# A change to a kernel

A Trainium2 kernel in raw Bass. Each change is traced through the code before it is run; then its result is given, and at the end why.

## The inputs

From the reference program:

~~~python
D_MODEL = 1024
BATCH = 1
SEQ = 256
DEPTH = 2
N_META = 16
A_HEADS = 8
A_HEAD_DIM = 64
KV_LATENT = 128
IDX_HEADS = 8
IDX_DIM = 64
TOPK_MAX = 256
Q_BLOCK = 128
R_HEADS = 4
R_QK_DIM = 64
R_V_DIM = 128
R_CHUNK = 128
ROPE_BASE = 10000.0
N_EXPERTS = 64
N_GROUPS = 8
TOP_GROUPS = 4
TOP_K = 8
D_EXPERT = 256
D_SHARED = 256
ROUTE_SCALE = 2.5
MOE_BLOCK = 128
DN_ALPHA = (2 * DEPTH) ** 0.25
DN_BETA = (8 * DEPTH) ** -0.25
EPS = 1e-6
IN_COLS = (A_HEADS * A_HEAD_DIM, KV_LATENT, IDX_HEADS * IDX_DIM, IDX_DIM, IDX_HEADS,
           R_HEADS * R_QK_DIM, R_HEADS * R_QK_DIM, R_HEADS * R_V_DIM, R_HEADS * R_V_DIM)
D_IN = sum(IN_COLS)
SPLIT_POINTS = tuple(int(v) for v in np.cumsum(IN_COLS)[:-1])
V_COL_START = SPLIT_POINTS[6]
V_COL_END = SPLIT_POINTS[7]
MIX_WIDTH = A_HEADS * A_HEAD_DIM + R_HEADS * R_V_DIM
kernel_name = "hymba_dsa_retnet_deepnorm_moe"
_drawn_inputs = setup_inputs
def setup_inputs(seed: int = 0) -> dict:
    key = jax.random.key(seed)
    ks = jax.random.split(key, 24)
    L = DEPTH
    def nrm(k, shape, scale):
        return jax.random.normal(k, shape, jnp.float32) * scale
    x = nrm(ks[0], (BATCH, SEQ, D_MODEL), 1.0)
    meta_tokens = nrm(ks[1], (N_META, D_MODEL), 1.0)
    w_in = nrm(ks[2], (L, D_MODEL, D_IN), D_MODEL ** -0.5)
    w_in = w_in.at[:, :, V_COL_START:V_COL_END].multiply(DN_BETA)
    w_uk = nrm(ks[3], (L, A_HEADS, A_HEAD_DIM, KV_LATENT), KV_LATENT ** -0.5)
    w_uv = nrm(ks[4], (L, A_HEADS, KV_LATENT, A_HEAD_DIM), KV_LATENT ** -0.5 * DN_BETA)
    kv_norm_w = 1.0 + nrm(ks[5], (L, KV_LATENT), 0.02)
    ret_norm_w = 1.0 + nrm(ks[6], (L, R_HEADS * R_V_DIM), 0.02)
    w_o = nrm(ks[7], (L, MIX_WIDTH, D_MODEL), MIX_WIDTH ** -0.5 * DN_BETA)
    ln1_g = 1.0 + nrm(ks[8], (L, D_MODEL), 0.02)
    ln1_b = nrm(ks[9], (L, D_MODEL), 0.02)
    w_router = nrm(ks[10], (L, D_MODEL, N_EXPERTS), D_MODEL ** -0.5)
    router_bias = nrm(ks[11], (L, N_EXPERTS), 0.01)
    w_gate = nrm(ks[12], (L, N_EXPERTS, D_MODEL, D_EXPERT), D_MODEL ** -0.5)
    w_up = nrm(ks[13], (L, N_EXPERTS, D_MODEL, D_EXPERT), D_MODEL ** -0.5)
    w_down = nrm(ks[14], (L, N_EXPERTS, D_EXPERT, D_MODEL), D_EXPERT ** -0.5 * DN_BETA)
    ws_gate = nrm(ks[15], (L, D_MODEL, D_SHARED), D_MODEL ** -0.5)
    ws_up = nrm(ks[16], (L, D_MODEL, D_SHARED), D_MODEL ** -0.5)
    ws_down = nrm(ks[17], (L, D_SHARED, D_MODEL), D_SHARED ** -0.5 * DN_BETA)
    ln2_g = 1.0 + nrm(ks[18], (L, D_MODEL), 0.02)
    ln2_b = nrm(ks[19], (L, D_MODEL), 0.02)
    return {"x": x, "meta_tokens": meta_tokens, "w_in": w_in, "w_uk": w_uk, "w_uv": w_uv,
            "kv_norm_w": kv_norm_w, "ret_norm_w": ret_norm_w, "w_o": w_o,
            "ln1_g": ln1_g, "ln1_b": ln1_b, "w_router": w_router, "router_bias": router_bias,
            "w_gate": w_gate, "w_up": w_up, "w_down": w_down,
            "ws_gate": ws_gate, "ws_up": ws_up, "ws_down": ws_down,
            "ln2_g": ln2_g, "ln2_b": ln2_b}
def setup_inputs(seed=0):
    import zlib
    import numpy as np
    out = dict(_drawn_inputs(seed))
    spreads = {}
    factors = {'kv_norm_w': 8.0, 'ret_norm_w': 3.068}
    for name, (base, spread) in spreads.items():
        noise = np.random.default_rng([zlib.crc32(name.encode()), seed]).standard_normal(out[name].shape)
        drawn = base * np.exp(spread * noise) if base else spread * noise
        out[name] = __import__('jax').numpy.asarray(drawn.astype(out[name].dtype))
    for name, factor in factors.items():
        out[name] = (out[name] * factor).astype(out[name].dtype)
    return out
~~~

## The kernel

This version passes the check below. Parts that the changes do not touch are left out, as marked.

~~~python
from contextlib import ExitStack
import numpy as np
import concourse.bass as bass
from concourse import mybir
F32 = mybir.dt.float32
I32 = mybir.dt.int32
ALU = mybir.AluOpType
ACT = mybir.ActivationFunctionType
AX = mybir.AxisListType.X
D = 1024
SEQ = 256
DEPTH = 2
META = 16
T = META + SEQ
A_HEADS, A_DIM, LAT = 8, 64, 128
I_HEADS = 8
N_SEL = min(256, SEQ // 4)
R_HEADS, R_QK, R_V = 4, 64, 128
E, GROUPS, TOP_GROUPS = 64, 8, 4
F = 256
EPS = 1e-6
ALPHA = (2 * DEPTH) ** 0.25
ROUTE_SCALE = 2.5
# ... lines 24 to 31 stand in the diff
ROW = QUARTER + E
XG = 4 * ROW
FAR = 4096.0
NEG = -1e30
TAKEN = -3e38
V, KEY, QI, QA, QK, G = range(6)
IN_COLS = [(1736, 2248), None, (640, 1152), (0, 512), (1224, 1736), (2248, 2760)]
KEY_PARTS = [(512, 640, 0), (1152, 1224, 128)]
KEY_W = 200
QUERIES = [[0, 1, 2], [1, 2]]
FIRST = [0, META]
def tally(rows):
    at, tables = 0, []
    for names in rows:
        t = {}
        for name in names:
            at += 1
            t[name] = at
# ... lines 50 to 68 left out
TURNED = dict(zip(EVENTS, tally([[(n, half) for n in TURN_ORDER[e] for half in range(1 if n == 0 else 2)] for e in EVENTS])))
# ... lines 70 to 80 left out
OUT_BANKS = [(7,), (2, 3), (0, 1)]
SUM_BANKS = [(4,), (0, 1), (2, 3)]
# ... lines 83 to 96 left out
LATENT = [[(0, [0])] + [(g + 1, list(range(1 + 4 * g, 5 + 4 * g))) for g in range(4)],
          [(g + 1, list(range(4 * g, 4 * g + 4))) for g in range(4)]]
LATENT_BASE = [0, 5]
CONSTS = [("ident", 128), ("ones", 128), ("alpha", 128), ("cos", 96), ("sin", 96), ("decay", 4 * DEC), ("decay0", T),
          ("causal", 144 + 272), ("causal0", 16), ("iota_t", T), ("tri", 64), ("half", 8), ("quarter", 1)]
N_CONST = sum(n for _, n in CONSTS)
def shape_constants():
    p = np.arange(128)
    c = {"ident": np.eye(128), "ones": np.ones((128, 128)), "alpha": ALPHA * np.eye(128)}
    half = R_QK // 2
    inv = (np.float32(10000.0) ** (-np.arange(half, dtype=np.float32) / np.float32(half))).astype(np.float32)
    cos, sin = np.zeros((128, 3, half)), np.zeros((128, 3, half))
    for n, (t0, w) in enumerate(CHUNKS):
# ... lines 110 to 115 left out
    c["decay"] = np.concatenate([f[:, cols] for f in fall for cols in (slice(0, 256), slice(0, 128))], axis=1)
    c["decay0"] = np.concatenate([np.where(np.arange(32)[:, None] < META, f[0:32], 0.0) for f in fall], axis=0)
# ... lines 118 to 120 left out
    c["iota_t"] = np.tile(np.arange(T) - FAR, (128, 1))
    c["tri"] = np.tile((np.arange(8)[None, :] < np.arange(8)[:, None]).reshape(1, 64), (128, 1))
    c["half"] = np.stack([(p // 32 == b) & (p // 64 == e) for b in range(4) for e in range(2)], axis=1)
    c["quarter"] = (4 * FAR + p // 32)[:, None]
    return np.concatenate([np.asarray(c[n], np.float64) for n, _ in CONSTS], axis=1).astype(np.float32)
def decoder_kernel(nc, a, out):
    ctx = ExitStack()
    with ctx:
# ... lines 129 to 134 left out
        bank = [ctx.enter_context(nc.psum_tensor(f"bank{i}", [128, 512], F32)) for i in range(8)]
# ... lines 136 to 169 left out
        def carve(sizes):
            at, views = 0, {}
            for name, n in sizes:
                views[name] = region[:, at:at + n]
                at += n
            assert at <= REGION, at
            return views
        mx = carve([("qa", 4 * T), ("qi", 4 * T), ("kw", T), ("kd", T), ("ckvF", T), ("spare", 1360), ("ckv", 3 * 128),
# ... lines 178 to 190 left out
        sg_tmp = mx["rl"][:, 0:512]
        qkT = mx["qk"].rearrange("p (b t) -> p b t", t=T)
        latT = mx["lat"].rearrange("p (h t) -> p h t", t=T)
        masks = {1: mx["mask"][:, 0:144], 2: mx["mask"][:, 144:416]}
        work = mx["work"]
        mixT = [qaT[:, b, :] for b in range(4)] + [qkT[:, b, :] for b in range(4)]
        pT = region[:, 1088:4160].rearrange("p (g j q) -> p g j q", g=2, j=3)
        decayed = region[:, 2624:4160].rearrange("p (h n) -> p h n", h=4)
        decayed0 = region[:, 1088:1088 + T]
# ... lines 200 to 211 stand in the diff
        xgT = mo["xgT"].rearrange("p (b k s) -> p b k s", b=2, k=KC)
        y_sb = mo["y"].rearrange("p (b n) -> p b n", b=2)
        selg = mo["selg"].rearrange("p (b t) -> p b t", b=2)
        gates = mo["gates"].rearrange("p (c e) -> p c e", c=3)
        rows3 = {n: mo[n].rearrange("p (c e) -> p c e", c=3)
                 for n in ("score", "biased", "best2", "grp", "rank", "picked", "chosen", "tmp")}
        cube = {n: mo[n].rearrange("p (c g e) -> p c g e", c=3, g=8) for n in ("best2", "gt", "eq", "biased")}
        hidden = [mo["hid0"], mo["selg"][:, 0:F], mo["selg"][:, F:2 * F]]
        hsT = mo["hsT"].rearrange("p (j t) -> p j t", j=2)
        wsd = mx["lat"][:, 0:2048].rearrange("p (j n) -> p j n", j=2)
        wsgu = region[:, 2 * XG:2 * XG + 4096].rearrange("p (k n) -> p k n", k=KC)
        rank_i = sb("rank_i", [128, 4 * PAIRS], I32)
        count_i = sb("count_i", [1, 1], I32)
        k, at = {}, 0
        for name, n in CONSTS:
            k[name] = const[:, at:at + n]
            at += n
# ... lines 229 to 317 left out
        left_ready = sem("left_ready")
        list_step = per_layer("list_step")
        quads_ready = per_layer("quads_ready")
# ... lines 321 to 365 left out
        def meta_quads(b, cols, rows=META):
            return [bank[b][32 * q:32 * q + rows, 0:cols] for q in range(4)]
        block = ctx.enter_context(nc.Block())
        @block.sync
        def _(sp):
# ... lines 371 to 373 left out
            def load_key(l):
                for c0, c1, at in KEY_PARTS:
                    src = w_in_v[l:l + 1, :, :, c0:c1].rearrange("l p k n -> (l p) k n")
                    sp.dma_start(in_slot(KEY)[:, :, at:at + c1 - c0], src).then_inc(w_in_in[KEY], 16)
# ... lines 378 to 380 left out
            def load_pair(l, r, i, u, part, first):
                s = part + 3 * u
                if not first:
                    used, per = ((gates_used[l], 1), (gu_done[l], 1), (y_done[l], 2))[part]
                    sp.wait_ge(used, per * (r * PAIRS + i * 2 + u - 1))
                q = l * PAIRS + i * 2 + u
# ... lines 387 to 389 left out
            def load_next_in(l, rounds, skipped=False):
                for s in range(6):
                    used, per = ((gates_used[l - 1], 1), (gu_done[l - 1], 1), (y_done[l - 1], 2))[s % 3]
                    sp.wait_ge(used, per * (rounds * PAIRS + PAIRS - 1 + s // 3))
# ... lines 394 to 408 left out
            sp.dma_start(h_tok[0:META, 0, :], a["meta_tokens"]).then_inc(h_in[0], 16)
# ... lines 410 to 412 left out
            for l in range(DEPTH):
# ... lines 414 to 435 left out
                for n in QUERIES[l]:
                    t0, w = CHUNKS[n]
                    sp.dma_start(h_quads[t0:t0 + w, :, QUARTER:ROW], gates[0:w, n, :].unsqueeze(1).to_broadcast([w, 4, E]))\
# ... lines 439 to 441 left out
                with sp.Fori(1, PAIRS // 2) as i:
# ... lines 443 to 445 left out
                with sp.If(most > CAP):
                    with sp.Fori(1, ROUNDS) as r:
                        with sp.Fori(0, PAIRS // 2) as i:
# ... lines 449 to 461 left out
        def _(pe):
            ident = k["ident"]
            mm = pe.matmul
            def turn_h(event, n):
                t0, w = CHUNKS[n]
                if event == "start":
                    pe.wait_ge(h_in[n], 16)
                    rows = h_tok[0:w, n, :].rearrange("t (p k) -> t k p", k=KC)
                else:
# ... lines 471 to 473 left out
                    rows = xhat[event[1]][0:w, n, :].rearrange("t (p k) -> t k p", k=KC)
                for half, b in enumerate(TURN_BANKS[event][n]):
                    per = KC if n == 0 else 4
                    for j in range(per):
                        last = pe.transpose(bank[b][:, j * w:(j + 1) * w], rows[:, half * 4 + j, :], ident[0:w, 0:w])
                    last.then_inc(hT_turned, 1)
            def features_ready(event, n):
                if n:
                    pe.wait_ge(hT_act, FEATURE_ACT[event][n])
# ... lines 483 to 494 stand in the diff
                    for q, o in enumerate(meta_quads(SUM_BANKS[0][0], 256)):
                        last = mm(o, selg[:, u, 0:META], y_sb[:, u, q * 256:(q + 1) * 256], start=False, stop=stop,
                                  skip_group_check=True)
                else:
                    t0, w = CHUNKS[n]
                    last = mm(bank[SUM_BANKS[n][half]][0:w, :], selg[:, u, t0:t0 + w], y_sb[:, u, half * 512:(half + 1) * 512],
                              start=False, stop=stop, skip_group_check=True)
                return last
            def round_(l, r, shared_piece=None):
                def two_pairs(i, first=False, final=False):
                    for u in range(2):
# ... lines 506 to 513 left out
                        for part in range(2):
# ... lines 515 to 517 left out
                            for kk in range(KC):
                                for e in range(2):
                                    last = mm(bank[5][64 * e:64 * e + 64, part * F:(part + 1) * F],
                                              xgT[:, u, kk, 64 * e:64 * e + 64], w[:, e, kk, :],
# ... lines 522 to 531 left out
                        elif shared_piece:
                            for at in range(3):
                                shared_piece(at)
                        pe.wait_ge(h_ready[l], r * 32 + p + 1)
                        for j in range(2):
                            last = pe.transpose(bank[7][:, j * 128:(j + 1) * 128], mo["h"][:, j * 128:(j + 1) * 128], ident)
# ... lines 538 to 545 left out
                        for half in range(2):
                            for j in range(2):
                                for e in range(2):
                                    last = mm(bank[6 + half][64 * e:64 * e + 64, :],
                                              mo["h2"][:, j * 128 + 64 * e:j * 128 + 64 * e + 64],
                                              w[:, e, j, half * 512:(half + 1) * 512], start=(j == 0), stop=(j == 1))
                            last.then_inc(y_done[l], 1)
                two_pairs(0, first=True)
                with pe.Fori(1, PAIRS // 2 - 1) as i:
                    two_pairs(i)
                two_pairs(PAIRS // 2 - 1, final=True)
            def last_sums(l, r, done):
                pe.wait_ge(y_ready[l], r * 64 + 64)
                pe.wait_ge(selg_ready[l], r * 32 + 32)
                for n, half in SUM_ORDER[l]:
                    scatter(l, 1, n, half, stop=True).then_inc(done, 1)
# ... lines 562 to 565 left out
            for l in range(DEPTH):
                before = "start" if l == 0 else (l - 1, 1)
                lo = FIRST[l]
# ... lines 569 to 573 left out
                def project_tokens(name, k0=0, k1=KC):
# ... lines 575 to 577 left out
                    for kk in range(k0, k1):
                        if name == "v1" and kk == 4:
                            pe.wait_ge(v_rest_in, l * 16 + 16)
                        if n:
                            last = mm(bank[b][0:w, :], hT[:, kk, t0:t0 + w], in_slot(s)[:, kk, :], start=(kk == 0), stop=(kk == KC - 1))
                        else:
                            for q, o in enumerate(meta_quads(b, 128, 32)):
                                last = mm(o, hT[:, kk, 0:32], in_slot(s)[:, kk, q * 128:(q + 1) * 128],
# ... lines 586 to 588 left out
                def project_features(name, s, at, width, t0):
                    for kk in range(KC):
                        last = mm(bank[PROJ_BANK[name]][0:width, 0:T - t0], in_slot(s)[:, kk, at:at + width], hT[:, kk, t0:T],
# ... lines 592 to 609 left out
                for n in (1, 2):
                    t0, w = CHUNKS[n]
                    last = pe.transpose(bank[6][0:w, n * 72:(n + 1) * 72], kwT[0:72, t0:t0 + w], ident[0:72, 0:72])
                last.then_inc(wi_turned, 1)
                pe.wait_ge(w_in_in[QI], l * 16 + 16)
                project_features("qi0", QI, 0, 128, lo)
                evacuated("ckv")
                for n, (t0, w) in enumerate(CHUNKS):
                    last = pe.transpose(bank[7][0:w, n * 128:(n + 1) * 128], ckvF[:, t0:t0 + w], ident)
                last.then_inc(ckv_turned, 1)
                project_features("qi1", QI, 128, 128, lo)
                evacuated("v0")
                project_features("qi2", QI, 256, 128, lo)
                pe.wait_ge(ckv_ready, l * 3 + 3)
                evacuated("v2")
                for n, (t0, w) in enumerate(CHUNKS):
                    last = pe.transpose(bank[5][:, t0:t0 + w], ckv[0:w, n, :], ident[0:w, 0:w])
                last.then_inc(ckvT_done, 1)
                project_features("qi3", QI, 384, 128, lo)
# ... lines 629 to 664 left out
                def logits(m):
# ... lines 666 to 674 left out
                    mm(bank[2 + m % 2][:, 0:KEYS[n]], q, ckvT[:, 0:KEYS[n]], start=True, stop=True).then_inc(logits_done, 1)
# ... lines 676 to 684 left out
                def out_latent(at, group, members):
                    n, cols = jobs[members[0]][0], 128 * len(members)
                    pe.wait_ge(prob_copied, jb + members[-1] + 1)
                    if at >= 2:
                        pe.wait_ge(olat_ready, LATENT_BASE[l] + at - 1)
# ... lines 690 to 704 left out
                for m in range(len(jobs) + 4):
# ... lines 706 to 711 left out
                    for at, (group, members) in enumerate(LATENT[l]):
                        if members[-1] == m - 4:
                            out_latent(at, group, members)
# ... lines 715 to 724 left out
                for h in range(R_HEADS):
                    r, c = 64 * (h % 2), h // 2
                    last = mm(bank[RET_BANK[0]][32 * h:32 * h + 32, 0:T - lo], qkT[r:r + 64, 2 + c, 0:32], qkT[r:r + 64, c, lo:T],
# ... lines 728 to 730 left out
                for c in range(2):
                    for q0, k0, at, w in ((16, 16, 0, 256), (144, 144, 256, 128)):
                        for e in range(2):
                            r, b = 64 * e, SCORE_BANK[2 * c + e]
                            last = mm(bank[b][:, at:at + w], qkT[r:r + 64, 2 + c, k0:k0 + 128], qkT[r:r + 64, c, q0:T],
# ... lines 736 to 740 left out
                for h in range(A_HEADS):
# ... lines 742 to 744 left out
                    last = mm(bank[OUT_A_BANK[h // 2]][r:r + 64, 0:T - lo], wuv[:, h, :], latT[:, h, lo:T], start=True, stop=True)
                    if h % 2:
                        last.then_inc(out_a_done, 1)
                def ret_values(n):
                    t0, w = CHUNKS[n]
                    b = bank[RET_BANK[n]]
                    if n == 0:
                        for h in range(R_HEADS):
                            rows = slice(32 * h, 32 * h + 32)
                            last = mm(b[rows, 0:128], decayed0[rows, 0:32], v_tok[rows, 0, h * 128:(h + 1) * 128], start=True, stop=True)
                    else:
                        hold_here(pe, ret_decayed, l * 5 + 1 + n)
                        mm(b[:, :], decayed0[:, t0 - lo:t0 - lo + 128], v_tok[:, 0, :], start=True, stop=False, skip_group_check=True)
                        for h in range(R_HEADS):
                            vs = slice(h * 128, (h + 1) * 128)
                            hold_here(pe, ret_decayed, l * 5 + 2 + h)
                            last = mm(b[:, vs], decayed[:, h, (n - 1) * 128:n * 128], v_tok[:, 1, vs], start=False, stop=(n == 1),
                                      skip_group_check=True)
                            if n == 2:
                                last = mm(b[:, vs], decayed[:, h, 256:384], v_tok[:, 2, vs], start=False, stop=True,
# ... lines 765 to 768 left out
                def turn_retained(n):
                    t0, w = CHUNKS[n]
                    hold_here(pe, ret_ready, RET[l][n])
                    if n == 0:
                        last = pe.transpose(bank[RET_BANK[0]][:, 0:128], o_ret[:, 0, 0:128], ident)
                    else:
                        for c in range(4):
                            last = pe.transpose(bank[RET_BANK[n]][:, c * w:(c + 1) * w], o_ret[0:w, n, c * 128:(c + 1) * 128], ident)
                    last.then_inc(ret_turned, 1)
                def project_out(n, half, kks):
                    t0, w = CHUNKS[n]
                    for kk in kks:
                        wo = ring[:, 1 + kk // 4, :].rearrange("p (k n) -> p k n", k=4)
                        if n == 0:
                            for q, o in enumerate(meta_quads(OUT_BANKS[0][0], 256)):
                                last = mm(o, mixT[kk][:, 0:w], wo[:, kk % 4, q * 256:(q + 1) * 256],
                                          start=(kk == 0), stop=(kk == KC - 1))
                        else:
                            last = mm(bank[OUT_BANKS[n][half]][0:w, :], mixT[kk][:, t0:t0 + w],
                                      wo[:, kk % 4, half * 512:(half + 1) * 512], start=(kk == 0), stop=(kk == KC - 1))
# ... lines 789 to 801 left out
                for n, half in MIXED[l]:
                    project_out(n, half, range(4, KC)).then_inc(mix_done, 1)
                    if l == 0 and (n, half) == (1, 1):
                        turn_h((l, 0), 0)
                    if (n, half) == (2, 0):
# ... lines 807 to 809 left out
                def router(t0, t1):
                    for kk in range(KC):
                        last = mm(bank[4][0:E, t0:t1], wr3[:, kk, :], hT[:, kk, t0:t1], start=(kk == 0), stop=(kk == KC - 1))
                    last.then_inc(router_sums, 1)
                def turn_scores(ns, part):
                    pe.wait_ge(router_copied, l * 2 + part + 1)
                    for n in ns:
                        t0, w = CHUNKS[n]
                        last = pe.transpose(bank[7][0:w, n * E:(n + 1) * E], mo["logitT"][0:E, t0:t0 + w], ident[0:E, 0:E])
                    last.then_inc(router_done, 1)
                def shared(n, k0=0, k1=KC):
                    t0, w = CHUNKS[n]
                    for kk in range(k0, k1):
                        if n:
                            last = mm(bank[7 - n][0:w, :], hT[:, kk, t0:t0 + w], wsgu[:, kk, :], start=(kk == 0), stop=(kk == KC - 1))
                        else:
                            for q in range(4):
                                last = mm(bank[7][32 * q:32 * q + META, 256:384], hT[:, kk, 0:META],
# ... lines 828 to 830 left out
                def turn_hidden(n):
                    t0, w = CHUNKS[n]
                    pe.wait_ge(hid_ready, SHARED[l][n])
                    b, c0 = (bank[7 - n], 0) if n else (bank[7], 384)
                    for j in range(2):
                        last = pe.transpose(b[:, c0 + j * w:c0 + (j + 1) * w], hidden[n][0:w, j * 128:(j + 1) * 128], ident[0:w, 0:w])
# ... lines 837 to 840 left out
                router(lo, 144)
# ... lines 842 to 844 left out
                turn_scores(QUERIES[l][:-1], 0)
                shared(1, 2, 4)
                features_ready((l, 0), 2)
                router(144, T)
                shared(1, 4, 5)
                turn_scores([2], 1)
                shared(1, 5, KC)
                shared(2, 0, 5)
                pe.wait_ge(const_in, 16)
# ... lines 854 to 864 stand in the diff
                    shared(0)
                def open_sums(n):
                    t0, w = CHUNKS[n]
                    if n == 0:
                        for q, o in enumerate(meta_quads(SUM_BANKS[0][0], 256)):
                            mm(o, k["alpha"][0:w, 0:w], h_tok[0:w, 0, q * 256:(q + 1) * 256], start=True, stop=False,
                               skip_group_check=True)
                    else:
                        for half, b in enumerate(SUM_BANKS[n]):
                            mm(bank[b][:, :], k["alpha"], h_tok[:, n, half * 512:(half + 1) * 512], start=True, stop=False,
                               skip_group_check=True)
                def shared_down(n, pieces):
                    t0, w = CHUNKS[n]
                    pe.wait_ge(shared_ready, SHARED[l][n])
                    for at in pieces:
                        if n == 0:
                            j, parts = at, [(o, q * 256, 256) for q, o in enumerate(meta_quads(SUM_BANKS[0][0], 256))]
                        else:
                            j, half = at // 2, at % 2
                            parts = [(bank[SUM_BANKS[n][half]][0:w, :], half * 512, 512)]
                        for o, c0, cols in parts:
                            last = mm(o, hsT[:, j, t0:t0 + w], wsd[:, j, c0:c0 + cols], start=False, stop=False,
# ... lines 887 to 904 left out
                pe.wait_ge(shared_ready, SHARED[l][QUERIES[l][0] if l == 0 else 2])
                def shared_piece(at):
                    last = shared_down(2, [at])
                    if l == 0 and at in (1, 2):
                        shared_down(0, [at - 1])
# ... lines 910 to 912 left out
                with pe.If(most > CAP):
# ... lines 914 to 921 left out
        def _(act):
# ... lines 923 to 963 left out
            def round_(l, r):
                def two_pairs(i, first=False, final=False):
                    for u in range(2):
# ... lines 967 to 970 left out
                        act.activation(mo["sg"], bank[5][:, 0:F], ACT.Sigmoid).then_inc(sig_ready[l], 1)
                        if not (first and u == 0):
                            act.wait_ge(scattered[l], r * 32 + p)
                        for half in range(2):
                            act.wait_ge(y_done[l], r * 64 + p * 2 + half + 1)
                            act.activation(y_sb[:, u, half * 512:(half + 1) * 512], bank[6 + half][:, :], ACT.Copy)\
                                .then_inc(y_ready[l], 1)
                two_pairs(0, first=True)
                with act.Fori(1, PAIRS // 2 - 1) as i:
                    two_pairs(i)
                two_pairs(PAIRS // 2 - 1, final=True)
            rows_to_features("start", 1)
            rows_to_features("start", 2)
            for l in range(DEPTH):
                lo = FIRST[l]
                jobs, jb = JOBS[l], JOB_BASE[l]
                def proj(name):
# ... lines 988 to 990 left out
                    if dst is not None:
# ... lines 992 to 1000 left out
                        else:
                            for q, o in enumerate(meta_quads(PROJ_BANK[name], 128)):
                                last = act.activation(dst[0:META, 0, q * 128:(q + 1) * 128], o, ACT.Copy)
# ... lines 1004 to 1006 left out
                    else:
                        copy((qiT if name[:2] == "qi" else qaT)[:, int(name[-1]), lo:T], b[:, 0:T - lo], proj_act)
# ... lines 1009 to 1036 left out
                def probs(m):
                    n, h = jobs[m]
                    at = next(j for j, (_, members) in enumerate(LATENT[l]) if m in members)
                    group, members = LATENT[l][at]
                    act.wait_ge(prob_turned, jb + m + 1)
                    if at >= 2 and m == members[0]:
                        act.wait_ge(olat_done, LATENT_BASE[l] + at - 1)
# ... lines 1044 to 1106 left out
                act.activation(mo["xg"], const[:, 0:2 * XG], ACT.Copy, scale=0.0).then_inc(rows_clear, 1)
# ... lines 1108 to 1117 left out
                def hidden_features(n):
                    t0, w = CHUNKS[n]
                    act.wait_ge(hid_turned, SHARED[l][n])
                    b, c0 = (bank[7 - n], 0) if n else (bank[7], 384)
                    copy(hsT[:, :, t0:t0 + w], b[:, c0:c0 + 2 * w].rearrange("p (j t) -> p j t", j=2), shared_ready)
# ... lines 1123 to 1131 left out
                with act.If(most > CAP):
# ... lines 1133 to 1137 left out
        def _(dve):
            steps = [0]
            def step(ins):
                steps[0] += 1
                ins.then_inc(dve_step, 1)
            def after_steps():
                dve.wait_ge(dve_step, steps[0])
            def rows_to_features(event, n):
# ... lines 1146 to 1148 left out
                ks = slice(0 if n == 0 else 4, KC)
# ... lines 1150 to 1157 left out
                if n == 0:
                    step(dve.tensor_tensor(dst, src, ln_gT[:, ph, l, :].unsqueeze(2).to_broadcast([128, KC, w]), ALU.mult))
                    after_steps()
                    dve.tensor_tensor(dst, dst, ln_bT[:, ph, l, :].unsqueeze(2).to_broadcast([128, KC, w]), ALU.add)\
                        .then_inc(hT_dve, 1)
                    return
                for kk in range(4, KC):
                    last = dve.tensor_scalar(hT[:, kk, t0:t0 + w], src[:, kk - 4, :], ln_gT[:, ph, l, kk:kk + 1],
                                             ln_bT[:, ph, l, kk:kk + 1], ALU.mult, ALU.add)
                last.then_inc(hT_dve, 1)
            def part_stats(l, ph, n, half):
                w = CHUNKS[n][1]
                dve.wait_ge(mix_done if ph == 0 else sums_done, (MIXED if ph == 0 else SUMMED)[l][(n, half)])
                if n == 0:
                    quads = meta_quads((OUT_BANKS if ph == 0 else SUM_BANKS)[0][0], 256)
                    if ph == 0:
                        for q, o in enumerate(quads):
                            x = h_tok[0:w, 0, q * 256:(q + 1) * 256]
                            step(dve.scalar_tensor_tensor(x, x, ALPHA, o, ALU.mult, ALU.add))
                        after_steps()
                        srcs = [h_tok[0:w, 0, j * 512:(j + 1) * 512] for j in range(2)]
                    else:
                        srcs = quads
# ... lines 1181 to 1183 left out
                if ph == 0:
                    src = h_tok[:, n, half * 512:(half + 1) * 512]
                    step(dve.scalar_tensor_tensor(src, src, ALPHA, bank[OUT_BANKS[n][half]][:, :], ALU.mult, ALU.add))
                    after_steps()
                else:
                    src = bank[SUM_BANKS[n][half]][:, :]
                step(dve.bn_stats(ln_stats[:, n, half, :], src))
# ... lines 1191 to 1197 left out
            def stats(l, ph, n):
                for half in range(2 if n else 1):
                    part_stats(l, ph, n, half)
                close_stats(l, ph, n)
            def shift(l, ph, n):
                w = CHUNKS[n][1]
                dve.wait_ge(ln_rstd_ready, NORM[(l, ph)][n])
                dve.tensor_scalar(ln_shift[0:w, n:n + 1], ln_mv[0:w, n, 0:1], ln_rstd[0:w, n:n + 1], -1.0, ALU.mult, ALU.mult)\
                    .then_inc(ln_shift_ready, 1)
            def normalise(l, ph, n):
                src = h_tok[:, n, 512:D] if ph == 0 else bank[SUM_BANKS[n][1]][:, :]
                dve.tensor_scalar(xhat[ph][:, n, 512:D], src, ln_mv[:, n, 0:1], ln_rstd[:, n:n + 1], ALU.subtract, ALU.mult)\
                    .then_inc(xhat_dve, 1)
            def finish(l, ph, n):
# ... lines 1212 to 1216 left out
                step(dve.tensor_tensor(h_tok[0:w, n, :], xhat[ph][0:w, n, :], ln_par[0:w, 0, :], ALU.mult))
# ... lines 1218 to 1251 left out
            def last_norm(l):
                def centre(n):
                    dve.wait_ge(ln_par_in, (2 * l + 2) * 32)
                    for half, b in enumerate(SUM_BANKS[n]):
                        cols = slice(half * 512, (half + 1) * 512)
                        step(dve.scalar_tensor_tensor(xhat[1][:, n, cols], bank[b][:, :], ln_mv[:, n, 0:1], ln_par[:, 0, cols],
                                                      ALU.subtract, ALU.mult))
                def scale(n):
                    dve.wait_ge(ln_rstd_ready, NORM[(l, 1)][n])
                    after_steps()
                    dve.scalar_tensor_tensor(h_tok[:, n, :], xhat[1][:, n, :], ln_rstd[:, n:n + 1], ln_par[:, 1, :],
                                             ALU.mult, ALU.add).then_inc(out_ready, 1)
                stats(l, 1, 1)
                centre(1)
                stats(l, 1, 2)
# ... lines 1267 to 1293 stand in the diff
                dve.tensor_scalar(mo["idf"], bank[7][:, 0:PAIRS], -1.0, None, ALU.mult).then_inc(idf_ready[l], 1)
                dve.wait_ge(idf_ready[l], r + 1)
            def round_(l, r, extra, shared_hidden=None):
                lo = FIRST[l]
                def turned(q, u, arrived, first=False):
                    dve.wait_ge(gathered[u][l], r * 1024 + arrived * 64)
                    if not first:
                        dve.wait_ge(gu_done[l], r * 32 + q - 1)
                    for b in range(4):
                        last = dve.transpose(xgT[:, u, :, 32 * b:32 * b + 32],
                                             xg[:, u, b, 0:QUARTER].rearrange("s (p k) -> s k p", k=KC))
                    last.then_inc(xt_ready[l], 1)
                def read_gate(q, u):
                    dve.scalar_tensor_tensor(mo["gpair"].rearrange("p (b e) -> p b e", b=4),
                                             xg[:, u, :, bass.ds(QUARTER + q * 2, 2)], 1.0,
                                             k["half"].rearrange("p (b e) -> p b e", b=4), ALU.mult, ALU.mult,
                                             accum_out=mo["gsel"][:, u:u + 1]).then_inc(gate_read[l], 1)
                if extra:
                    hold_here(dve, gather_over[l], r)
                    make_lists(l, r)
# ... lines 1314 to 1324 left out
                def two_pairs(i, first=False, final=False):
                    for u in range(2):
# ... lines 1327 to 1333 left out
                        dve.tensor_scalar(selg[:, u, lo:T], k["iota_t"][:, lo:T], mo["idf"][:, bass.ds(p, 1)],
                                          mo["gsel"][:, u:u + 1], ALU.is_equal, ALU.mult).then_inc(selg_ready[l], 1)
                        dve.wait_ge(sig_ready[l], r * 32 + p + 1)
                        dve.tensor_tensor(mo["ha"], mo["sg"], bank[5][:, 0:F], ALU.mult).then_inc(ha_ready[l], 1)
# ... lines 1338 to 1341 left out
                        dve.tensor_tensor(mo["h"], mo["ha"], bank[5][:, F:2 * F], ALU.mult).then_inc(h_ready[l], 1)
                        dve.wait_ge(ht_done[l], r * 32 + p + 1)
                        dve.tensor_copy(mo["h2"], bank[7][:, 0:F]).then_inc(ht_ready[l], 1)
                two_pairs(0, first=True)
                with dve.Fori(1, PAIRS // 2 - 1) as i:
                    two_pairs(i)
                two_pairs(PAIRS // 2 - 1, final=True)
# ... lines 1349 to 1353 left out
            for l in range(DEPTH):
                lo = FIRST[l]
# ... lines 1356 to 1360 left out
                dve.tensor_scalar(wi[:, 1:3, :], bank[6][:, 72:216].rearrange("p (c n) -> p c n", c=2)[:, :, 64:72],
                                  I_HEADS ** -0.5, None, ALU.mult).then_inc(wi_ready, 1)
                def proj(name):
                    dve.wait_ge(proj_done, PROJ[l][name])
                    dve.tensor_copy(qiT[:, int(name[-1]), lo:T], bank[PROJ_BANK[name]][:, 0:T - lo]).then_inc(proj_dve, 1)
                dve.wait_ge(ckv_ssq, l * 3 + 3)
                dve.tensor_scalar(ckv_var[:, :], ssq[:, :], 1.0 / LAT, EPS, ALU.mult, ALU.add).then_inc(ckv_var_ready, 1)
# ... lines 1368 to 1370 left out
                for n, (t0, w) in enumerate(CHUNKS):
                    dve.scalar_tensor_tensor(ckv[0:w, n, :], bank[7][0:w, n * 128:(n + 1) * 128], ckv_rstd[0:w, n:n + 1],
                                             kvn_w[0:w, :], ALU.mult, ALU.mult).then_inc(ckv_ready, 1)
# ... lines 1374 to 1376 left out
                def choose(n, first):
                    K = KEYS[n]
                    wk = work[:, 0:K]
                    for h in range(I_HEADS):
# ... lines 1381 to 1383 left out
                        dve.scalar_tensor_tensor(wk, rl[:, m % 2, 0:K], wi[:, n, h:h + 1], causal[n] if h == 0 else wk,
                                                 ALU.mult, ALU.add).then_inc(index_added, 1)
# ... lines 1386 to 1391 left out
                    step(dve.tensor_scalar(masks[n], wk, -2e38, NEG, ALU.is_gt, ALU.mult))
# ... lines 1393 to 1401 left out
                for m in range(len(jobs) + 4):
                    if m < len(jobs):
# ... lines 1404 to 1412 left out
                        dve.tensor_scalar(neg_max[:, m:m + 1], row_max[:, m:m + 1], -(A_DIM ** -0.5), None, ALU.mult)\
# ... lines 1414 to 1417 left out
                    for at, (group, members) in enumerate(LATENT[l]):
                        if members[-1] == m - 4:
                            n = jobs[members[0]][0]
                            dve.wait_ge(olat_done, LATENT_BASE[l] + at + 1)
# ... lines 1422 to 1429 left out
                dve.tensor_tensor(decayed0[:, 0:T - lo], bank[RET_BANK[0]][:, 0:T - lo], k["decay0"][:, lo:T], ALU.mult)\
                    .then_inc(ret_decayed, 1)
                for h in range(R_HEADS):
                    if h % 2 == 0:
                        dve.wait_ge(ret_scores, l * 3 + 2 + h // 2)
                    dve.tensor_tensor(decayed[:, h, :], bank[SCORE_BANK[h]][:, 0:DEC], decay[:, h, :], ALU.mult)\
                        .then_inc(ret_decayed, 1)
                def ret_parts(n):
                    w = CHUNKS[n][1] if n else 128
                    return [(4 * n + h, slice(0, w), slice(h * 128, (h + 1) * 128)) for h in range(R_HEADS if n else 1)]
                def ret_norm(n):
                    b = bank[RET_BANK[n]]
                    dve.wait_ge(ret_out, RET[l][n])
                    for c, rows, cols in ret_parts(n):
                        step(dve.bn_stats(ret_stats[rows, c, :], b[rows, cols]))
                    after_steps()
                    for c, rows, cols in ret_parts(n):
                        step(dve.bn_aggr(ret_mv[rows, c, :], ret_stats[rows, c, :]))
# ... lines 1448 to 1450 left out
                def ret_gate(n):
                    dve.wait_ge(ret_rstd_ready, RET[l][n])
                    for c, rows, cols in ret_parts(n):
                        step(dve.tensor_scalar(o_ret[rows, n, cols], bank[RET_BANK[n]][rows, cols],
                                               ret_mv[rows, c, 0:1], ret_rstd[rows, c:c + 1], ALU.subtract, ALU.mult))
# ... lines 1456 to 1458 left out
                    dve.tensor_tensor(o, o, g_, ALU.mult).then_inc(ret_ready, 1)
                ret_norm(1)
                ret_norm(2)
                ret_gate(1)
                if l == 0:
                    ret_norm(0)
                ret_gate(2)
                if l == 0:
                    ret_gate(0)
                mixer_norm(l)
                s3 = rows3
                own_chunks = slice(QUERIES[l][0], 3)
# ... lines 1471 to 1476 stand in the diff
                step(dve.tensor_tensor(part["biased"], part["score"], rbias[:, :].unsqueeze(1).to_broadcast([128, nq, E]), ALU.add))
                after_steps()
                for n in QUERIES[l]:
                    for gr in range(GROUPS):
                        step(dve.max(cube["best2"][:, n, gr, :], cube["biased"][:, n, gr, :]))
                after_steps()
                step(dve.tensor_tensor(part["grp"], cubes["best2"][:, :, :, 0], cubes["best2"][:, :, :, 1], ALU.add))
                after_steps()
                other = part["grp"].unsqueeze(2).to_broadcast([128, nq, 8, 8])
                own = part["grp"].unsqueeze(3).to_broadcast([128, nq, 8, 8])
                step(dve.tensor_tensor(cubes["gt"], other, own, ALU.is_gt))
                step(dve.tensor_tensor(cubes["eq"], other, own, ALU.is_equal))
                after_steps()
                gt = mo["gt"].rearrange("p (c n) -> p c n", c=3)[:, own_chunks, :]
                eq = mo["eq"].rearrange("p (c n) -> p c n", c=3)[:, own_chunks, :]
                step(dve.tensor_tensor(eq, eq, k["tri"].unsqueeze(1).to_broadcast([128, nq, 64]), ALU.mult))
# ... lines 1493 to 1495 left out
                step(dve.tensor_reduce(part["rank"], cubes["gt"], AX, ALU.add))
                after_steps()
                step(dve.tensor_scalar(part["rank"], part["rank"], TOP_GROUPS - 0.5, NEG, ALU.is_gt, ALU.mult))
                after_steps()
                step(dve.tensor_tensor(cubes["biased"], cubes["biased"], part["rank"].unsqueeze(3).to_broadcast([128, nq, 8, 8]),
                                       ALU.add))
                after_steps()
                for n in QUERIES[l]:
# ... lines 1504 to 1509 left out
                step(dve.tensor_tensor(part["tmp"], part["score"], part["chosen"], ALU.mult))
                after_steps()
                gsum, ginv = mo["gsum"][:, own_chunks], mo["ginv"][:, own_chunks]
                step(dve.tensor_reduce(gsum, part["tmp"], AX, ALU.add))
# ... lines 1514 to 1516 left out
                dve.scalar_tensor_tensor(gates[:, own_chunks, :], part["tmp"], ROUTE_SCALE,
                                         ginv.unsqueeze(2).to_broadcast([128, nq, E]), ALU.mult, ALU.mult)\
                    .then_inc(gates_ready, 1)
                def shared_hidden(n):
                    dve.wait_ge(shared_sig, SHARED[l][n])
                    w = CHUNKS[n][1]
                    if n:
                        parts = [(hidden[n], bank[7 - n][:, 0:F], bank[7 - n][:, F:2 * F])]
                    else:
                        parts = [(hidden[0][0:w, q * 128:(q + 1) * 128], bank[7][32 * q:32 * q + w, 256:384],
                                  bank[7][32 * (q + 2):32 * (q + 2) + w, 256:384]) for q in range(2)]
                    for o, g, _ in parts:
                        step(dve.tensor_tensor(o, o, g, ALU.mult))
                    after_steps()
                    for o, _, u in parts:
# ... lines 1532 to 1543 stand in the diff
                most = dve.value_load(count_i[0:1, 0:1], min_val=0, max_val=T)
                round_(l, 0, False, shared_hidden)
                with dve.If(most > CAP):
                    with dve.Fori(1, ROUNDS) as r:
                        round_(l, r, True)
                    hold_here(dve, extra_done[l], EXTRA_SUMS[l])
                if l + 1 < DEPTH:
                    expert_norm(l)
                else:
                    last_norm(l)
        @block.gpsimd
        def _(pool):
            steps = [0]
            def step(ins):
                steps[0] += 1
                ins.then_inc(pool_step, 1)
# ... lines 1560 to 1579 left out
            def finish(l, n):
                rows = slice(0, CHUNKS[n][1])
# ... lines 1582 to 1585 left out
                step(pool.tensor_tensor(h_tok[rows, n, :], xhat[0][rows, n, :], ln_par[rows, 0, :], ALU.mult))
                after_steps()
                pool.tensor_tensor(h_tok[rows, n, :], h_tok[rows, n, :], ln_par[rows, 1, :], ALU.add).then_inc(h_ready_tok, 1)
            def round_(l, r, between=None):
                hold_here(pool, ids_ready[l], r + 1)
                for q in range(PAIRS):
# ... lines 1592 to 1595 left out
                    for b in range(4):
                        at = b * PAIRS + q
                        pool.indirect_dma_start(out=xg[:, u, b, :], out_offset=None, in_=h_rows,
                                                in_offset=bass.IndirectOffsetOnAxis(ap=rank_i[:, at:at + 1], axis=0),
# ... lines 1600 to 1612 left out
            pool.dma_start(retn_w0[:, :], a["ret_norm_w"][0:1, :].rearrange("l (h v) -> (l h) v", h=R_HEADS)
                           .unsqueeze(1).to_broadcast([R_HEADS, 32, R_V])).then_inc(retn_w0_in, 16)
            for l in range(DEPTH):
# ... lines 1616 to 1619 left out
                for j, n in enumerate((1, 2, 0)):
# ... lines 1621 to 1624 left out
                    cs = cos3[0:w, n, :].unsqueeze(1).to_broadcast([w, 8, 32])
                    sn = sin3[0:w, n, :].unsqueeze(1).to_broadcast([w, 8, 32])
                    pool.wait_ge(proj_act, PROJ_ACT[l][f"qk{n}"])
                    for s in range(2):
                        step(pool.tensor_tensor(xa[:, :, s, :], x[:, :, s, :], cs, ALU.mult))
                        step(pool.tensor_tensor(xb[:, :, s, :], x[:, :, 1 - s, :], sn, ALU.mult))
# ... lines 1631 to 1637 left out
                for n in RET_ORDER[l]:
                    w, cols, weight = (CHUNKS[n][1], 4 * R_V, retn_w) if n else (128, R_V, retn_w0)
                    pool.wait_ge(gate_sig, RET[l][n])
                    pool.tensor_tensor(gate[0:w, n, 0:cols], gate[0:w, n, 0:cols], sg_tmp[0:w, 0:cols], ALU.mult).then_inc(gate_mul, 1)
                    pool.wait_ge(gate_mul, RET[l][n])
                    pool.tensor_tensor(gate[0:w, n, 0:cols], gate[0:w, n, 0:cols], weight[0:w, :], ALU.mult).then_inc(gate_ready, 1)
# ... lines 1644 to 1646 left out
                rstd(l, 0, QUERIES[l][0])
                pool.memset(mo["score"], 0.5).then_inc(moe_clear, 1)
                for n, then in zip(QUERIES[l], QUERIES[l][1:]):
# ... lines 1650 to 1652 left out
                for n in QUERIES[l]:
# ... lines 1654 to 1666 left out
                with pool.If(most > CAP):
# ... lines 1668 to 1693 left out
~~~

## The check

Each version is built for the chip and then run in the instruction-level simulator with its race detector on. The run must end, and the outputs must be finite and agree with the reference within bounds. A version can fail by a data race, a semaphore race, a deadlock, NaN or inf, wrong values, a read of memory that it has not written, or a refusal by the build. The simulator fills memory that was never written with NaN and refuses most reads of bytes that still belong to an earlier tile.

## Change 1, to the kernel above

~~~diff
--- before.py
+++ after.py
@@ -24,8 +24,9 @@
 KC = D // 128
 CHUNKS = [(0, 16), (16, 128), (144, 128)]
 KEYS = [16, 144, 272]
-CAP = 64
+CAP = 32
 EXTRA = 4
+SPLIT = 144
 ROUNDS = 1 + EXTRA
 PAIRS = E // 2
 QUARTER = D // 4
@@ -200,12 +201,12 @@
         logit = mx["logit"].rearrange("p (b t) -> p b t", t=T)
         o_ret = rot
         xhat = [region[:, at:at + 3072].rearrange("p (b n) -> p b n", b=3) for at in (9143, 9192)]
-        mo = carve([("xg", 2 * XG), ("xgT", 2 * 1024), ("y", 2 * 1024), ("selg", 2 * T), ("left", T),
+        mo = carve([("xg", 2 * XG), ("xgT", 2 * 1024), ("y", 2 * 1024), ("selg", 2 * T), ("left", SPLIT),
                     ("gates", 192), ("logitT", T), ("score", 192),
                     ("biased", 192), ("best2", 192), ("grp", 24),
                     ("gt", 192), ("eq", 192), ("rank", 24), ("picked", 192), ("chosen", 192), ("tmp", 192),
                     ("gsum", 3), ("ginv", 3), ("cmax", 1), ("sg", 256), ("ha", 256), ("h", 256), ("h2", 256),
-                    ("hid0", 256), ("quads", 256)])
+                    ("hid0", 256), ("quads", 128)])
         mo.update({name: region[:, at:at + n] for name, at, n in
                    (("hsT", 14536, 2 * T), ("list", 15080, CAP), ("idf", 15144, PAIRS), ("gsel", 15176, 2), ("gpair", 15178, 8))})
         xg = mo["xg"].rearrange("p (u b n) -> p u b n", u=2, b=4)
@@ -483,12 +484,11 @@
                 pe.wait_ge(hT_dve, FEATURE_DVE[event][n])
             def turn_lists(l, r):
                 hold_here(pe, quads_ready[l], r + 1)
-                own = ident[0:64, 0:64].rearrange("p (q e) -> p e q", e=2)
-                for e in range(2):
-                    mm(bank[7][64 * e:64 * e + 64, 0:PAIRS], mo["list"][0:64, :], own[:, e, :], start=True, stop=True)
                 for b in range(4):
-                    last = mm(bank[7][:, PAIRS * (b + 1):PAIRS * (b + 2)], mo["quads"][0:64, 128 * (b % 2):128 * (b % 2) + 128],
-                              own[:, b // 2, :], start=True, stop=True)
+                    e, rows = b // 2, slice(64 * (b % 2), 64 * (b % 2) + 64)
+                    own = ident[rows, rows].rearrange("p (q e) -> p e q", e=2)[:, e, :]
+                    mm(bank[7][32 * b:32 * b + 32, 0:PAIRS], mo["list"][rows, :], own, start=True, stop=True)
+                    last = mm(bank[7][:, PAIRS * (b + 1):PAIRS * (b + 2)], mo["quads"][rows, :], own, start=True, stop=True)
                 last.then_inc(list_turned[l], 1)
             def scatter(l, u, n, half, stop=False):
                 if n == 0:
@@ -854,11 +854,12 @@
                 pe.wait_ge(chosen_ready, l + 1)
                 ch = rows3["chosen"]
                 for n in QUERIES[l]:
-                    t0, w = CHUNKS[n]
-                    pe.transpose(bank[4][0:64, t0:t0 + w], ch[0:w, n, :], ident[0:w, 0:w])
+                    w, at, c0 = CHUNKS[n][1], n // 2, 0 if n == 0 else META
+                    mm(bank[4][64 * at:64 * at + 64, c0:c0 + w], ch[0:w, n, :], ident[0:w, 0:w], start=True, stop=True)
                 for n in QUERIES[l]:
-                    last = mm(bank[4][:, 448:512], k["ones"][0:CHUNKS[n][1], :], ch[0:CHUNKS[n][1], n, :],
-                              start=(n == QUERIES[l][0]), stop=(n == 2))
+                    w, at = CHUNKS[n][1], n // 2
+                    last = mm(bank[4][:, 384 + 64 * at:448 + 64 * at], k["ones"][0:w, :], ch[0:w, n, :],
+                              start=(n in (QUERIES[l][0], 2)), stop=(n > 0))
                 last.then_inc(chosen_turned, 1)
                 shared(2, 5, KC)
                 if l == 0:
@@ -1267,27 +1268,26 @@
                 scale(1)
                 centre(2)
                 scale(2)
-            def make_lists(l, r, j0=0, j1=CAP // 8):
-                left = mo["left"][0:64, FIRST[l]:T]
-                for j in range(j0, j1):
-                    eight = mo["list"][0:64, 8 * j:8 * j + 8]
+            def make_lists(l, r):
+                left = mo["left"][:, FIRST[l]:SPLIT]
+                for j in range(CAP // 8):
+                    eight = mo["list"][:, 8 * j:8 * j + 8]
                     dve.max(eight, left).then_inc(list_step[l], 1)
                     hold_here(dve, list_step[l], r * (CAP // 4) + 2 * j + 1)
                     dve.match_replace(left, eight, left, 0.0).then_inc(list_step[l], 1)
                     hold_here(dve, list_step[l], r * (CAP // 4) + 2 * j + 2)
             def first_lists(l):
-                left = mo["left"][0:64, FIRST[l]:T]
+                left = mo["left"][:, FIRST[l]:SPLIT]
                 for j in range(CAP // 8):
-                    eight = mo["list"][0:64, 8 * j:8 * j + 8]
+                    eight = mo["list"][:, 8 * j:8 * j + 8]
                     dve.max(eight, left).then_inc(list_step[l], 1)
                     dve.wait_ge(list_step[l], 2 * j + 1)
                     dve.match_replace(left, eight, left, 0.0).then_inc(list_step[l], 1)
                     dve.wait_ge(list_step[l], 2 * j + 2)
             def repeat_lists(l, r):
                 dve.wait_ge(list_step[l], r * (CAP // 4) + CAP // 4)
-                dve.tensor_copy(mo["quads"][0:64, :].rearrange("p (h q s) -> p h q s", h=2, q=4),
-                                mo["list"][0:64, :].rearrange("p (h s) -> p h s", h=2).unsqueeze(2).to_broadcast([64, 2, 4, 32]))\
-                    .then_inc(quads_ready[l], 1)
+                dve.tensor_copy(mo["quads"].rearrange("p (q s) -> p q s", q=4),
+                                mo["list"].unsqueeze(1).to_broadcast([128, 4, CAP])).then_inc(quads_ready[l], 1)
             def read_lists(l, r):
                 dve.wait_ge(list_turned[l], r + 1)
                 dve.tensor_scalar(rank_i[:, :], bank[7][:, PAIRS:5 * PAIRS], -4.0, k["quarter"], ALU.mult, ALU.add).then_inc(ids_ready[l], 1)
@@ -1471,6 +1471,8 @@
                 nq = len(QUERIES[l])
                 part = {n: s3[n][:, own_chunks, :] for n in s3}
                 cubes = {n: cube[n][:, own_chunks, :, :] for n in cube}
+                if l == 0:
+                    step(dve.memset(mo["left"][64:128, 0:META], 0.0))
                 dve.wait_ge(h_ready_tok, NORM[(l, 0)][2])
                 dve.wait_ge(score_ready, SCORED[l])
                 dve.wait_ge(small_moe, l * 32 + 32)
@@ -1532,12 +1534,14 @@
                         last = dve.tensor_tensor(o, o, u, ALU.mult)
                     last.then_inc(hid_ready, 1)
                 dve.wait_ge(chosen_turned, l + 1)
-                dve.scalar_tensor_tensor(mo["left"][0:64, lo:T], bank[4][0:64, lo:T], -1.0, k["iota_t"][0:64, lo:T],
+                dve.scalar_tensor_tensor(mo["left"][0:64, lo:SPLIT], bank[4][0:64, lo:SPLIT], -1.0, k["iota_t"][0:64, lo:SPLIT],
                                          ALU.mult, ALU.mult).then_inc(left_ready, 1)
-                dve.wait_ge(left_ready, l + 1)
+                dve.scalar_tensor_tensor(mo["left"][64:128, META:SPLIT], bank[4][64:128, META:SPLIT], -1.0,
+                                         k["iota_t"][64:128, SPLIT:T], ALU.mult, ALU.mult).then_inc(left_ready, 1)
+                dve.wait_ge(left_ready, l * 2 + 2)
                 first_lists(l)
                 repeat_lists(l, 0)
-                step(dve.tensor_reduce(mo["cmax"][0:1, :], bank[4][0:1, 448:512], AX, ALU.max))
+                step(dve.tensor_reduce(mo["cmax"][0:1, :], bank[4][0:1, 384:512], AX, ALU.max))
                 after_steps()
                 dve.tensor_copy(count_i[0:1, :], mo["cmax"][0:1, :]).then_inc(count_ready, 1)
                 hold_here(dve, count_ready, l + 1)
~~~

### Trace

1. Diff in order. (a) `CAP` 64→32, new `SPLIT = 144`. (b) carve: `left` 272→144 columns, `quads` 256→128, later names shift. (c) `turn_lists`: lists on 128 partitions, bank 7. (d) chosen block: bank 4, halves on partitions 0–63 and 64–127, counts in columns 384:512. (e) `make_lists`, `first_lists`, `repeat_lists` on 128 partitions. (f) memset of `left[64:128, 0:META]` for l=0. (g) two writes of `left`, `left_ready` 2 per layer, `cmax` over 128 counts.

2. Layout. `ROW` = 256+64 = 320 and `XG` = 1280. `xg` 0:2560, `xgT` to 4608, `y` to 6656, `selg` to 7200, `left` 7200:7344 (was :7472), `gates` 7344:7536, `logitT` 7536:7808, `score` 7808:8000, `biased` :8192, `best2` :8384, `grp` :8408, `gt` :8600, `eq` :8792, `rank` :8816, `picked` :9008, `chosen` :9200, `tmp` :9392, `gsum`, `ginv`, `cmax` :9399, `sg` :9655, `ha` :9911, `h` :10167, `h2` :10423, `hid0` :10679, `quads` :10807. The fixed views start at 14536. `list` is 15080:15112, ahead of `idf` at 15144. `wsgu` at 2560:6656 is untouched.

3. Does the shift make a buffer meet a live tenant? `xhat[0]` is 9143:12215. `chosen` and `tmp` meet it, as before, but they are written after `dve.wait_ge(h_ready_tok, NORM[(l, 0)][2])`. `xhat[1]` at 9192 is written after the sums, when routing scratch is dead. `logitT` is written after router matmuls, which follow every `project_out` on PE. The one early writer is `pool.memset(mo["score"], 0.5)`, now at 7808:8000 instead of 7936:8128. It may run while later chunks of `project_out` still read `qkT`. The offset of `qk` is in a left-out line, so this cannot be decided from the printed code.

4. Chosen turned. For l=0, n=0: w=16, at=0, c0=0, so `bank[4][0:64, 0:16]`. n=1: at=0, c0=16, so `[0:64, 16:144]`. n=2: at=1, so `[64:128, 16:144]`. Each is `ch.T @ ident`, K=w, M=64, N=w, fp32 to PSUM, output start 0 or 64. `router_copied` was awaited in `turn_scores`, so the old bank 4 contents have been used.

5. Counts. Does the second `start` damage the first group? l=0: n=0 starts at columns 384:448, n=1 accumulates with stop, then n=2 starts at 448:512. The Trainium skill's PSUM page says a first matmul clears bits across the bank, not data. The first group has ended and its data stays. l=1: n=1 starts and stops at 384:448, n=2 at 448:512. All 128 count columns are written before the reduce, which waits `chosen_turned`.

6. `left`. Lower half: `[0:64, lo:144]` = chosen × (4096 − t). Upper: bank columns 16:144 (128 wide) with `iota_t[64:128, 144:272]` (128 wide), giving global t 144..271. One PSUM and one SBUF input, both starting at partition 64. Upper columns 0:16 come from the memset for l=0, closed by later `after_steps()`. For l=1, `FIRST` is 16, so those columns are not read. The memset comes after `mixer_norm`, whose statistics need every `mix_done`.

7. `left_ready`. DVE waits 2 and then 4, matching two increments per layer. Could PE open the n=0 sums in bank 4 on an old threshold of this semaphore? Lines 887 to 904 are left out. The `cmax` reduction reads bank 4 even later than `left` is made, so an ordering that protects that bank in the earlier version would have to come after the reduction, and would cover the new upper read. A wait on `left_ready` itself would have been short of the `cmax` read already; the waits themselves are left out of the print, so some doubt stays.

8. Lists. Four trips: `max` raises `list_step` to 1, `match_replace` to 2, finally 7 and 8; `repeat_lists` waits r·8+8. For r=1 the holds are 9 to 16. Five rounds give 160 places per expert per half, against at most 144 tokens. `most > CAP` tests the larger of the two half counts, so an overflow above 32 enters the extra rounds.

9. `repeat_lists` writes 4×32 = 128 columns of `quads` on 128 partitions, source `[128, 4, 32]` by broadcast. Both shapes match.

10. `turn_lists`. b=0: e=0, rows 0:64, output `[0:32, 0:32]`; b=1: e=0, rows 64:128, output 32:64; b=2: e=1, rows 0:64, output 64:96; b=3: e=1, rows 64:128, output 96:128. `own[p, q]` is 1 where p=2q+e, on the 64-block of the diagonal, so output is list slot s of expert 2q+e. All 128 rows of `idf` are covered, and `half` still assigns partitions 64e..64e+63 to expert e. `quads` gives `[128, 32]` at columns 32(b+1), partition 32·quarter+s. `rank_i` = −4(4096−t)+16384+quarter = 4t+quarter, as the quarter gather needs. Empty places give index 16384 or more and `idf` 0, which never equals the negative `iota_t`.

11. Row tiles. Consecutive matmuls with rows 0:64 and 64:128 now write bank 7, the `quads` outputs over all quadrants. The skill's PSUM page says writes from different row tiles of one tiling mode into one bank and quadrant can collide on silicon. Here the output bytes are disjoint, all come from PE, and MATMULs start and complete in program order. Whether the simulator refuses the pattern is not shown; it is a hardware concern that remains.

12. Extra rounds. The skill says random routing nothing; the mean load is about 18 per half, and a load above 32 would only use the loop. `left` persists at 7200:7344, and no mo buffer overlaps it. `hold_here(dve, gather_over[l], r)` comes before `list` is rewritten.

13. Weighing. Index arithmetic, counts and semaphore totals agree. The riskiest new access is the read of `bank[4][64:128, META:SPLIT]`; its data is closed by `dve.wait_ge(chosen_turned, l + 1)`. Remaining doubts are the row tiles in bank 7, the moved `score` memset and unseen waits around bank 4, all of which would be races. The forecast is a pass.

Verdict before the run: it passes the check (chance of passing: 73 in 100).

### Result

The version failed with a data race.

~~~text
PsumBankConflict: PSUM bank conflict (core 0): PE WRITE(bank7) and the earlier PE WRITE(bank7) both use PSUM bank 7, partitions 0-31, and nothing orders them: the earlier instruction is PE instruction #575 and engine PE is only synchronized with PE instructions through #569. PSUM collision: two Tensor Engine matmuls from different row tiles (stationary operands at SBUF partitions 0 and 64, tiling mode 64x128) write the same PSUM bank quadrant (partitions 0-127 and 0-127) without ordering. The PE array runs different row tiles of one tiling mode concurrently; on trn2 this is NRT error 1004 (PSUM_COLLISION) at 4 or more fp32 columns per matmul and silently wrong sums at 1-2 columns.
Prior Instruction I-1115 :  PE Matmult out=[dt.float32@bank7_set+32:[[512, 128], [1, 32]]] in=[dt.float32@const_set:[[3161, 64], [2, 32]], dt.float32@region_set+10679:[[15232, 64], [1, 128]]] start_tensor_calc=True stop_tensor_calc=True tile_size=(64, 128) tile_position=(0, 0) 
Current Instruction I-1117 :  PE Matmult out=[dt.float32@bank7_set+64:[[512, 128], [1, 32]]] in=[dt.float32@const_set+202368:[[3161, 64], [2, 32]], dt.float32@region_set+985527:[[15232, 64], [1, 128]]] start_tensor_calc=True stop_tensor_calc=True tile_size=(64, 128) tile_position=(64, 0) 
~~~

## Trying a fix

Step 11 found it. I-1115 is the `quads` matmul for b=0 (`rows` 0:64) and I-1117 the one for b=1 (`rows` 64:128). Both write bank 7, partitions 0-127. A repair must keep one row tile; unlike splitting banks, full-height operands need no further free bank.

~~~diff
--- before.py
+++ after.py
@@ -486,8 +486,8 @@
                 hold_here(pe, quads_ready[l], r + 1)
                 for b in range(4):
-                    e, rows = b // 2, slice(64 * (b % 2), 64 * (b % 2) + 64)
-                    own = ident[rows, rows].rearrange("p (q e) -> p e q", e=2)[:, e, :]
-                    mm(bank[7][32 * b:32 * b + 32, 0:PAIRS], mo["list"][rows, :], own, start=True, stop=True)
-                    last = mm(bank[7][:, PAIRS * (b + 1):PAIRS * (b + 2)], mo["quads"][rows, :], own, start=True, stop=True)
+                    e, c0 = b // 2, 64 * (b % 2)
+                    own = ident[:, c0:c0 + 64].rearrange("p (q e) -> p e q", e=2)[:, e, :]
+                    mm(bank[7][32 * b:32 * b + 32, 0:PAIRS], mo["list"], own, start=True, stop=True)
+                    last = mm(bank[7][:, PAIRS * (b + 1):PAIRS * (b + 2)], mo["quads"], own, start=True, stop=True)
                 last.then_inc(list_turned[l], 1)
             def scatter(l, u, n, half, stop=False):
~~~

Every matmul of `turn_lists` now contracts over 128 partitions, so no two row tiles meet in bank 7. Column q of `own` holds a single 1, at partition 64·(b % 2)+2q+e, so the selected values are unchanged. The other half is multiplied by zero; it is finite, because `list` and `quads` are written on all 128 partitions. Shapes and semaphore totals stay. The risk left is a hidden fault in bank 4 or in later rounds, which seems small. Chance of passing: 83 in 100.

The patched version passed the check.

The run confirms that bank 7 no longer meets two row tiles; the patched version was not run on a chip. The patch cures the fault and adds no wait. It gives up only the half-height operands; `CAP`, the carve and the split lists stay. "A repair must keep one row tile" is false: a semaphore wait between the two row tiles' products would also do. No other printed place of the change shows the slip.

## Why change 1 failed

The rule is on the PSUM page of the Trainium skill and in the message: different row tiles of one tiling mode may not write one bank × quadrant at the same time. Disjoint columns do not help. Before the change every product of `turn_lists` read its operands from partitions 0:64, so one row tile wrote the bank. The page measures an error at four or more fp32 columns for two row tiles of one tiling mode, and these outputs are wider; whether a chip would be harmed here is not shown.

The trace in hindsight. Step 11 went wrong. It found the exact pair and cited the rule, then set it aside: "the output bytes are disjoint, all come from PE, and MATMULs start and complete in program order". The page's rule goes by bank × quadrant, not by bytes, and it names two TensorE writes as the case; program order does not stop row tiles from overlapping. It rightly left open whether the simulator refuses the pattern, but step 13 forecast a pass all the same, although the check's text lists data races and exempts no such pair.

Step 13 then ranked the read of `bank[4][64:128, META:SPLIT]` as the riskiest new access, above the bank 7 writes that failed. Step 10's index arithmetic is sound. Step 12's "The skill says random routing nothing" is garbled; its mean of about 18 per half is only a uniform-routing estimate (144·8/64). Step 3 left the moved `score` memset open. The patched version keeps the same carve and passed with the race detector on, so the run reported no race there or at bank 4, the doubt of step 7. The lines that would show why, the offset of `qk` and the waits around bank 4, are left out.

To carry over. When a change gives matmuls operands in different row tiles, here at SBUF partitions 0 and 64, list the bank and quadrants each product writes. Writes from two row tiles of one tiling mode into one bank × quadrant, with nothing but queue order between them, can collide, even in disjoint columns.
